# A change to a kernel

A Trainium2 kernel in raw Bass for eight cores. Each change is traced through the code before it is run; then its result is given, and at the end why.

## The inputs

From the reference program:

~~~python
D_MODEL = 1024
BATCH = 1
SEQ = 2048
DEPTH = 1
CHUNK = 64
Q_BLOCK = 128
D_MIX = D_MODEL
SB_HEAD_DIM = 64
SB_HEADS = (D_MIX // 2) // SB_HEAD_DIM
SB_W = SB_HEADS * SB_HEAD_DIM
MLA_V_DIM = 64
MLA_HEADS = (D_MIX - SB_W) // MLA_V_DIM
MLA_W = MLA_HEADS * MLA_V_DIM
MLA_NOPE_DIM = 64
MLA_ROPE_DIM = 32
MLA_QK_DIM = MLA_NOPE_DIM + MLA_ROPE_DIM
MLA_Q_RANK = (3 * D_MODEL) // 8
MLA_KV_RANK = D_MODEL // 4
ROPE_BASE = 10000.0
IN_SPLITS = (SB_W, SB_W, SB_W, MLA_Q_RANK, MLA_KV_RANK, MLA_ROPE_DIM)
D_IN = sum(IN_SPLITS)
D_FF = 4 * D_MODEL
LN_EPS = 1e-5
RMS_EPS = 1e-6
DEEPNORM_ALPHA = (2.0 * DEPTH) ** 0.25
DEEPNORM_BETA = (8.0 * DEPTH) ** -0.25
N_MOD = 6
kernel_name = "hybrid_sb_mla_deepnorm_adaln_block"
_drawn_inputs = setup_inputs
def setup_inputs(seed: int = 0) -> dict:
    key = jax.random.key(seed)
    ks = jax.random.split(key, 24)
    f32 = jnp.float32
    nrm = lambda k, shape, s: jax.random.normal(k, shape, f32) * s
    L, D = DEPTH, D_MODEL
    x = jax.random.normal(ks[0], (BATCH, SEQ, D), f32)
    c = jax.random.normal(ks[1], (BATCH, D), f32)
    ln_in_g = 1.0 + nrm(ks[2], (D,), 0.02)
    ln_in_b = nrm(ks[3], (D,), 0.02)
    w_ada = nrm(ks[4], (L, D, N_MOD * D), 0.1 * D ** -0.5)
    b_ada = nrm(ks[5], (L, N_MOD * D), 0.02)
    w_in_qk = nrm(ks[6], (L, D, 2 * SB_W), D ** -0.5)
    w_in_v = nrm(ks[7], (L, D, SB_W), D ** -0.5) * DEEPNORM_BETA
    w_in_lat = nrm(ks[8], (L, D, MLA_Q_RANK + MLA_KV_RANK + MLA_ROPE_DIM), D ** -0.5)
    w_in = jnp.concatenate([w_in_qk, w_in_v, w_in_lat], axis=-1)
    q_norm_g = 1.0 + nrm(ks[9], (L, MLA_Q_RANK), 0.02)
    kv_norm_g = 1.0 + nrm(ks[10], (L, MLA_KV_RANK), 0.02)
    w_uq = nrm(ks[11], (L, MLA_Q_RANK, MLA_HEADS * MLA_QK_DIM), MLA_Q_RANK ** -0.5)
    w_uk = nrm(ks[12], (L, MLA_KV_RANK, MLA_HEADS * MLA_NOPE_DIM), MLA_KV_RANK ** -0.5)
    w_uv = nrm(ks[13], (L, MLA_KV_RANK, MLA_HEADS * MLA_V_DIM), MLA_KV_RANK ** -0.5) * DEEPNORM_BETA
    w_ukv = jnp.concatenate([w_uk, w_uv], axis=-1)
    w_o = nrm(ks[14], (L, D_MIX, D), D_MIX ** -0.5) * DEEPNORM_BETA
    ln1_g = 1.0 + nrm(ks[15], (L, D), 0.02)
    ln1_b = nrm(ks[16], (L, D), 0.02)
    w_up = nrm(ks[17], (L, D, D_FF), D ** -0.5)
    w_down = nrm(ks[18], (L, D_FF, D), D_FF ** -0.5) * DEEPNORM_BETA
    ln2_g = 1.0 + nrm(ks[19], (L, D), 0.02)
    ln2_b = nrm(ks[20], (L, D), 0.02)
    return {"x": x, "c": c, "ln_in_g": ln_in_g, "ln_in_b": ln_in_b,
            "w_ada": w_ada, "b_ada": b_ada, "w_in": w_in,
            "q_norm_g": q_norm_g, "kv_norm_g": kv_norm_g, "w_uq": w_uq, "w_ukv": w_ukv,
            "w_o": w_o, "ln1_g": ln1_g, "ln1_b": ln1_b,
            "w_up": w_up, "w_down": w_down, "ln2_g": ln2_g, "ln2_b": ln2_b}
def setup_inputs(seed=0):
    import zlib
    import numpy as np
    out = dict(_drawn_inputs(seed))
    spreads = {}
    factors = {'ln_in_b': 2.769,
     'q_norm_g': 8.0,
     'kv_norm_g': 8.0,
     'w_uq': 3.2,
     'ln1_g': 2.744,
     'ln1_b': 2.737,
     'ln2_g': 2.84,
     'ln2_b': 2.95}
    for name, (base, spread) in spreads.items():
        noise = np.random.default_rng([zlib.crc32(name.encode()), seed]).standard_normal(out[name].shape)
        drawn = base * np.exp(spread * noise) if base else spread * noise
        out[name] = __import__('jax').numpy.asarray(drawn.astype(out[name].dtype))
    for name, factor in factors.items():
        out[name] = (out[name] * factor).astype(out[name].dtype)
    return out
~~~

## The kernel

This version passes the check below. Parts that the changes do not touch are left out, as marked.

~~~python
from contextlib import ExitStack
import numpy as np
import concourse.bass as bass
from concourse import mybir
ALU = mybir.AluOpType
ACT = mybir.ActivationFunctionType
AX = mybir.AxisListType
F32 = mybir.dt.float32
F32R = mybir.dt.float32r
CORES = 8
P = 128
SEQ = 2048
OWN = SEQ // CORES
D = 1024
KD = D // P
TG = 512
NG = SEQ // TG
TILES = SEQ // P
OT = OWN // P
HEADS = 8
HD = 64
ROPE = 32
QK = HD + ROPE
SBW = HEADS * HD
Q_RANK = 384
KV_RANK = 256
KQ = Q_RANK // P
KV = KV_RANK // P
LATW = KV_RANK + 2 * ROPE
# ... lines 30 to 37 left out
C_AT, LNG_AT, LNB_AT, LN1G_AT, LN1B_AT, ADA_AT, KVG_AT, QG_AT = 0, 8, 16, 24, 32, 40, 88, 90
CONST_COLS = 93
SHIFT1, SCALE1, GATE1, SHIFT2, SCALE2, GATE2 = range(6)
class Chain:
    def __init__(self, eng, sem):
        self.eng, self.sem, self.n = eng, sem, 0
    def step(self, instruction):
        self.n += 1
        instruction.then_inc(self.sem, 1)
        self.eng.wait_ge(self.sem, self.n)
class Scope:
# ... lines 49 to 57 left out
    def sb(self, name, shape, dtype=F32):
        return self.ctx.enter_context(self.nc.sbuf_tensor(f"{self.phase}_{name}", shape, dtype))
    def psum(self, name, shape):
        return self.ctx.enter_context(self.nc.psum_tensor(f"{self.phase}_{name}", shape, F32))
    def sem(self, name):
        self.sems.append(self.nc.alloc_semaphore(f"{self.phase}_{name}"))
        return self.sems[-1]
    def block(self):
        return self.ctx.enter_context(self.nc.Block())
def at_least(eng, sem, count):
    if count > 0:
        eng.wait_ge(sem, count)
def products(pe, out, wh, wl, xh, xl, first, last):
    pe.matmul(out, wh, xh, start=first, stop=False)
    pe.matmul(out, wl, xh, start=False, stop=False)
    return pe.matmul(out, wh, xl, start=False, stop=last)
def layer_norm_moments(nc, own, x, stats, moments):
    nc.vector.bn_stats(stats[:, 0, :], x[:, 0:512])
    own.step(nc.vector.bn_stats(stats[:, 1, :], x[:, 512:1024]))
    own.step(nc.vector.bn_aggr(moments, stats[:, :, :].rearrange("p a b -> p (a b)")))
def refine_rsqrt(nc, own, rstd, var, root, tmp):
    own.step(nc.vector.reciprocal(rstd, root))
    own.step(nc.vector.tensor_tensor(tmp, rstd, rstd, ALU.mult))
    own.step(nc.vector.scalar_tensor_tensor(out=tmp, in0=tmp, scalar=-0.5, in1=var, op0=ALU.mult, op1=ALU.mult))
    own.step(nc.vector.scalar_tensor_tensor(out=rstd, in0=tmp, scalar=1.5, in1=rstd, op0=ALU.add, op1=ALU.mult))
# ... lines 83 to 129 stand in the diff
            nc.scalar.activation(c_sig[:, :], cols[:, C_AT:C_AT + KD], ACT.Sigmoid).then_inc(c_sigmoid, 1)
            act.wait_ge(var_made, 1)
            nc.scalar.activation(root[:, :], var[:, :], ACT.Sqrt).then_inc(root_made, 1)
# ... lines 133 to 194 stand in the diff
    half, g = i // NG, NG - 1 - i % NG
    source = W["k"][4 * half:4 * half + 4, :, g * TG:(g + 1) * TG].rearrange("h p t -> p h t")
    eng.dma_start(stick_keys(R, i).bitcast(F32), source).then_inc(R["k_loaded"][i % 2], 16)
def phase_keys(nc, T, W, R, A):
    BANKS = 5
    JOBS = 20
    LAT, SBK, SBV, LATE = 0, 4, 8, 12
    OWN_G, OQ, OLAT, OPAIR, OROT, OWN_JOBS = NG, 0, 4, 6, 10, 12
# ... lines 203 to 217 stand in the diff
        lat_h, lat_l = (s.sb(n, [P, KV, TG], F32R) for n in ("lat_h", "lat_l"))
        keys = s.sb("keys", [P, 2, 2, TG], F32R)
        vals = s.sb("vals", [P, 2, HEADS, 2 * HD], F32R)
        rot = s.sb("rot", [3 * ROPE, TG], F32R)
        table = s.sb("table", [P, 4, 2 * ROPE])
        table_own = s.sb("table_own", [P, 2, OWN])
# ... lines 224 to 239 stand in the diff
        keys_stored = [s.sem(f"keys_stored{i}") for i in range(2)]
        vals_stored = [s.sem(f"vals_stored{i}") for i in range(2)]
        rot_stored = s.sem("rot_stored")
        dve_own = s.sem("dve_own")
        block = s.block()
        cols = R["cols"]
        FIRST = 4 + 4 + 2
        ADA = 4 * KD
# ... lines 248 to 270 left out
        def weight_raw(i):
            piece = raw[:, piece_of(i) % SLOTS, :]
            whole = 8 <= i < FIRST or i >= OWN_U
            return piece if whole else piece.rearrange("p (k n) -> p k n", k=KD)
# ... lines 275 to 320 left out
        def _(sp):
# ... lines 322 to 365 left out
            for g in range(NG):
# ... lines 367 to 376 left out
                last = g == NG - 1
# ... lines 378 to 416 left out
        def _(act):
            def weight_high(i):
                n = piece_of(i)
                act.wait_ge(raw_loaded[n % SLOTS], 16 * (n // SLOTS + 1))
                if OWN_Q <= i < OWN_C:
                    act.wait_ge(job_done, (NG - 1) * JOBS + SBV)
                elif OWN_C <= i < OWN_U:
                    act.wait_ge(job_done, (NG - 1) * JOBS + LATE)
                elif i >= OWN_U:
                    act.wait_ge(job_done, OWN_G * JOBS + OLAT)
                nc.scalar.activation(weight_target(i, True), weight_raw(i), ACT.Copy).then_inc(w_high, 1)
            def slice_high(g, k):
                act.wait_ge(turn_read, turn(g, k) + 1)
                if g and k == 0:
                    act.wait_ge(job_done, (g - 1) * JOBS + LATE)
                if g and k == KD:
                    act.wait_ge(job_done, g * JOBS)
                nc.scalar.activation(high_of(g, k), h_f[:, read(g, k) % F_RING, 0:columns_of(g)], ACT.Copy).then_inc(turn_high, 1)
            def rotary_high(g):
                u = turn(g, KD + KV)
                act.wait_ge(turned, u + 1)
# ... lines 438 to 440 left out
                nc.scalar.activation(rot[0:ROPE, :], flat, ACT.Copy).then_inc(turn_high, 1)
            def key_high(g, j):
                q = pair_slot(g, j)
                act.wait_ge(job_done, g * JOBS + j + 1)
                at_least(act, keys_stored[q % 2], 16 * (q // 2))
                nc.scalar.activation(keys[0:HD, q % 2, 0, :], ps[0:HD, j % BANKS, :], ACT.Copy)
                nc.scalar.activation(keys[HD:P, q % 2, 1, :], ps[HD:P, j % BANKS, :], ACT.Copy).then_inc(job_high, 1)
            def value_high(g, j):
                r = value_slot(g, j)
                act.wait_ge(job_done, g * JOBS + j + 1)
                at_least(act, vals_stored[r % 2], 16 * (r // 2))
                nc.scalar.activation(vals[:, r % 2, :, 0:HD], ps[:, j % BANKS, :].rearrange("p (h n) -> p h n", h=HEADS), ACT.Copy).then_inc(job_high, 1)
            def query_high(j):
                q = pair_slot(OWN_G, j)
                act.wait_ge(job_done, OWN_G * JOBS + j + 1)
                if j < OLAT:
                    act.wait_ge(keys_stored[q % 2], 16 * (q // 2))
                to = queries_at(j)
                for half in range(2):
                    rows = slice(half * HD, (half + 1) * HD)
                    other = slice((1 - half) * HD, (2 - half) * HD)
                    nc.scalar.activation(to[other, half, 0:OWN], ps[rows, j % BANKS, 0:OWN], ACT.Copy)
                    out = nc.scalar.activation(to[rows, half, 0:OWN], ps[rows, j % BANKS, 0:OWN], ACT.Copy)
                out.then_inc(job_high, 1)
            def squares(g, j, t, width):
# ... lines 466 to 486 stand in the diff
                    if j == SBV:
                        slice_high(g, KD)
                        slice_high(g, KD + 1)
                    value_high(g, j)
                    if j == SBV + 1:
                        rotary_high(g)
                    if g == NG - 1:
                        weight_high(OWN_Q + j - SBV)
# ... lines 495 to 515 left out
            for j in range(OROT, OWN_JOBS):
                r = value_slot(OWN_G, j)
                act.wait_ge(rot_made, j - OROT + 1)
                act.wait_ge(vals_stored[r % 2], 16 * (r // 2))
                nc.scalar.activation(vals[:, r % 2, 0:2, :].rearrange("p a b -> p (a b)"), junk[:, 0:OWN], ACT.Copy).then_inc(job_high, 1)
        @block.gpsimd
        def _(pool):
            def weight_low(i):
                pool.wait_ge(w_high, i + 1)
                nc.gpsimd.tensor_tensor(weight_target(i, False), weight_raw(i), weight_target(i, True).bitcast(F32), ALU.subtract).then_inc(w_low, 1)
# ... lines 526 to 533 stand in the diff
            for g in range(NG):
                slice_low(g, KD)
                slice_low(g, KD + 1)
                if g == NG - 1:
                    for i in range(OWN_Q, OWN_C):
                        weight_low(i)
                for k in range(KD):
                    slice_low(g + 1, k)
# ... lines 542 to 548 left out
        def _(dve):
            own = Chain(dve, dve_own)
            def slice_read(g, k):
                u, v = turn(g, k), read(g, k)
                dve.wait_ge(turned, u + 1)
                at_least(dve, turn_low, v - F_RING + 1)
                to = h_f[:, v % F_RING, 0:columns_of(g)]
                source = ps_t[:, u % 2, :, :].rearrange("p a b -> p (a b)")[:, 0:columns_of(g)]
                if k < KD:
                    step = nc.vector.tensor_scalar(to, source, R["g1"][:, k:k + 1], R["b1"][:, k:k + 1], ALU.mult, ALU.add)
                else:
                    gain = (QG_AT if g == OWN_G else KVG_AT) + k - KD
                    step = nc.vector.tensor_scalar(to, source, cols[:, gain:gain + 1], None, ALU.mult)
                step.then_inc(turn_read, 1)
            def rotary_low(g):
                u = turn(g, KD + KV)
                dve.wait_ge(turn_high, u + 1)
                nc.vector.tensor_tensor(rot[ROPE:2 * ROPE, :], ps_t[0:ROPE, u % 2, :, :].rearrange("p a b -> p (a b)"), rot[0:ROPE, :].bitcast(F32), ALU.subtract).then_inc(turn_read, 1)
            def latent_scale(g, width):
                own.step(nc.vector.tensor_scalar(lvar[:, :], ssq[:, :], 1.0 / width, RMS_EPS, ALU.mult, ALU.add))
                dve.sem_inc(lvar_made, 1)
                dve.wait_ge(lroot_made, g + 1)
                refine_rsqrt(nc, own, lrstd[:, :], lvar[:, :], lroot[:, :], tmp[:, :])
            def normalise_latents(g):
# ... lines 573 to 578 left out
                dve.sem_inc(latn_made, 1)
            def key_low(g, j):
                q = pair_slot(g, j)
                dve.wait_ge(job_high, g * JOBS + j + 1)
                nc.vector.tensor_tensor(keys[HD:P, q % 2, 0, :], ps[0:HD, j % BANKS, :], keys[0:HD, q % 2, 0, :].bitcast(F32), ALU.subtract)
                nc.vector.tensor_tensor(keys[0:HD, q % 2, 1, :], ps[HD:P, j % BANKS, :], keys[HD:P, q % 2, 1, :].bitcast(F32), ALU.subtract).then_inc(job_low, 1)
            def value_low(g, j):
                r = value_slot(g, j)
                dve.wait_ge(job_high, g * JOBS + j + 1)
                nc.vector.tensor_tensor(vals[:, r % 2, :, HD:2 * HD], ps[:, j % BANKS, :].rearrange("p (h n) -> p h n", h=HEADS), vals[:, r % 2, :, 0:HD].bitcast(F32), ALU.subtract).then_inc(job_low, 1)
            def query_low(j):
                to = queries_at(j)
                dve.wait_ge(job_high, OWN_G * JOBS + j + 1)
                for half in range(2):
                    rows = slice(half * HD, (half + 1) * HD)
# ... lines 594 to 597 left out
                out.then_inc(job_low, 1)
            def modulate(g, k):
                n = FIRST + g * KD + k
                dve.wait_ge(raw_loaded[n % SLOTS], 16 * (n // SLOTS + 1))
                if k == 0:
                    at_least(dve, mod_summed, g)
                    step = nc.vector.tensor_scalar(partial[:, :], raw[:, n % SLOTS, :], R["c_act"][:, 0:1], None, ALU.mult)
                else:
                    dve.wait_ge(ada_used, g * KD + k)
                    step = nc.vector.scalar_tensor_tensor(out=partial[:, :], in0=raw[:, n % SLOTS, :], scalar=R["c_act"][:, k:k + 1], in1=partial[:, :], op0=ALU.mult, op1=ALU.add)
                step.then_inc(ada_used, 1)
# ... lines 609 to 619 stand in the diff
                    dve.wait_ge(job_high, g * JOBS + LAT + t + 1)
# ... lines 621 to 626 stand in the diff
                    key_low(g, j)
                    for k in (j - SBK,) if g < NG - 1 else range(2 * (j - SBK), 2 * (j - SBK) + 2):
                        modulate(g, k)
                    t = j - SBK
                    if t < tiles:
                        dve.wait_ge(x_loaded[t], 16 * (g + 1))
                        layer_norm_moments(nc, own, x[:, t, :], stats, moments[:, t, :])
                own.step(nc.vector.tensor_scalar(var[:, :], moments[:, :, 1], LN_EPS, None, ALU.add))
                dve.sem_inc(var_made, 1)
                for j in range(SBV, LATE):
# ... lines 637 to 640 left out
                    if j == SBV + 1:
                        rotary_low(g)
                        dve.wait_ge(root_made, g + 1)
# ... lines 644 to 646 left out
                    if SBV < j < SBV + 3:
                        for t in (2 * (j - SBV) - 2, 2 * (j - SBV) - 1):
                            if t < tiles:
                                nc.vector.tensor_scalar(x[:, t, :], x[:, t, :], moments[:, t, 0:1], rstd[:, t:t + 1], ALU.subtract, ALU.mult).then_inc(xhat_made, 1)
# ... lines 651 to 653 left out
                dve.wait_ge(mod_summed, g + 1)
                m = 2 + g
                nc.vector.scalar_tensor_tensor(out=R["mod"][:, m, :], in0=ps_col[:, 0:KD], scalar=0.0 if m == SHIFT2 else 1.0, in1=cols[:, ADA_AT + m * KD:ADA_AT + (m + 1) * KD], op0=ALU.add, op1=ALU.add).then_inc(mod_taken, 1)
            dve.wait_ge(mod_taken, NG)
# ... lines 658 to 662 left out
            for t in range(OT):
                dve.wait_ge(job_high, OWN_G * JOBS + OLAT + t + 1)
# ... lines 665 to 673 left out
            dve.wait_ge(turn_low, read(OWN_G, KD + KQ))
            for j in range(OPAIR, OROT):
                query_low(j)
            for j in range(OROT, OWN_JOBS):
                r = value_slot(OWN_G, j)
                first, second = h_f[:, 0, 0:OWN], h_f[:, 1, 0:OWN]
                dve.wait_ge(job_done, OWN_G * JOBS + j + 1)
# ... lines 681 to 683 left out
                dve.sem_inc(rot_made, 1)
                dve.wait_ge(job_high, OWN_G * JOBS + j + 1)
                nc.vector.tensor_tensor(vals[:, r % 2, 2:4, :].rearrange("p a b -> p (a b)"), junk[:, 0:OWN], vals[:, r % 2, 0:2, :].rearrange("p a b -> p (a b)").bitcast(F32), ALU.subtract).then_inc(job_low, 1)
        @block.tensor
        def _(pe):
# ... lines 689 to 691 left out
            def turn_slice(g, k):
                at_least(pe, xhat_made, 4 * g if g < OWN_G else 4 * (NG - 1) + OT)
                to = turn_place(turn(g, k))
                for t in range(columns_of(g) // P):
                    mm = pe.transpose(to[:, t, :], x[:, t, k * P:(k + 1) * P], R["ident"][:, :])
                mm.then_inc(turned, 1)
            def turn_latents(g):
                pe.wait_ge(latn_made, g + 1)
                for k in range(KV):
                    to = turn_place(turn(g, KD + k))
                    for t in range(4):
                        mm = pe.transpose(to[:, t, :], lat[:, t, k * P:(k + 1) * P], R["ident"][:, :])
                    mm.then_inc(turned, 1)
            def turn_rotary(g):
                to = turn_place(turn(g, KD + KV))
                for t in range(4):
                    mm = pe.transpose(to[0:ROPE, t, :], lat[:, t, KV_RANK:KV_RANK + ROPE], R["ident"][:, :])
                mm.then_inc(turned, 1)
# ... lines 710 to 719 stand in the diff
                        if t == 0:
                            pe.wait_ge(turn_low, read(g, k) + 1)
                        mm = products(pe, out, h_h[:, k, rows], h_l[:, k, rows], wl_h[:, k, :], wl_l[:, k, :], k == 0, k == KD - 1)
                    mm.then_inc(job_done, 1)
                for m in range(4):
                    cs = slice(m * P, (m + 1) * P)
                    if g == 0:
                        pe.wait_ge(w_low, m + 1)
# ... lines 728 to 730 left out
                    mm.then_inc(job_done, 1)
                for t in range(4):
                    rows = slice(t * P, (t + 1) * P)
                    if g == 0:
                        pe.wait_ge(w_low, 8)
# ... lines 736 to 738 left out
                    mm.then_inc(job_done, 1)
# ... lines 740 to 743 left out
                if g == 0:
                    pe.wait_ge(w_low, FIRST)
                pe.wait_ge(turn_low, read(g, READS))
                for j in range(LATE, JOBS):
                    turn_slice(g + 1, j - LATE)
                    out = open_job(g, j)
                    for k in range(KV):
# ... lines 751 to 753 left out
                        else:
                            rows = slice(late(j) * P, (late(j) + 1) * P)
                            mm = products(pe, out, lat_h[:, k, rows], lat_l[:, k, rows], wu_h[:, k, SBW:2 * SBW], wu_l[:, k, SBW:2 * SBW], k == 0, k == KV - 1)
                    mm.then_inc(job_done, 1)
# ... lines 758 to 772 left out
            for t in range(OT):
                rows = slice(t * P, (t + 1) * P)
# ... lines 775 to 779 left out
            for k in range(KQ):
                to = turn_place(turn(OWN_G, KD + k))
# ... lines 782 to 798 left out
def phase_stick_breaking(nc, T, W, R, L, F):
# ... lines 800 to 806 left out
    with Scope(nc, "s") as s:
# ... lines 808 to 810 left out
        incl, rest, ident = (s.sb(n, [P, P], F32R) for n in ("incl", "rest", "ident"))
        zeros = s.sb("zeros", [P, TG], F32R)
# ... lines 813 to 828 left out
        const_loaded, const_made, zeros_made = s.sem("const_loaded"), s.sem("const_made"), s.sem("zeros_made")
# ... lines 830 to 851 left out
        def _(sp):
# ... lines 853 to 866 left out
            for i in range(3, 2 * NG):
                load_keys(i)
                load_values(i - 1)
                if i == 3:
                    sp.dma_start(L["krot"][0:3 * ROPE, :].bitcast(F32), W["rot"]).then_inc(l_loaded, 16)
                    for part in range(3):
                        rows = W["qr"][part // 2].rearrange("(h p) q -> p h q", p=ROPE)
# ... lines 874 to 918 left out
        def _(dve):
            dve.wait_ge(table_loaded, 32)
            for h in range(HEADS):
                step = nc.vector.tensor_copy(L["mq_r"][3 * ROPE:P, h, :], mask_q)
            step.then_inc(table_made, 1)
            dve.wait_ge(table_made, 2)
            for k in range(N + VALUES + 1):
# ... lines 926 to 947 left out
                if pair is not None:
                    dve.wait_ge(y_low_made, pair + 1)
                    first = pair % 2 * 2
                    for parity in range(2):
                        to = R["y"][parity * HD:(parity + 1) * HD, pair, :]
# ... lines 953 to 967 left out
        def _(pe):
# ... lines 969 to 982 left out
            def sums(n, triangle, done):
# ... lines 984 to 1031 left out
def phase_latent_attention(nc, W, R, L):
# ... lines 1033 to 1039 left out
    PER_HEAD = 6
# ... lines 1041 to 1045 left out
    with Scope(nc, "m") as s:
# ... lines 1047 to 1049 left out
        zeros = s.sb("zeros", [P, P], F32R)
        th = s.sb("th", [P, 2, TILES, OWN], F32R)
        tl = [R["hq"][:, :, :].rearrange("p a (b n) -> p (a b) n", b=2), s.sb("tl", [P, TILES, OWN], F32R)]
# ... lines 1053 to 1055 left out
        sums = s.sb("sums", [P, 2, 2, 4])
# ... lines 1057 to 1062 left out
        ps_t = s.psum("ps_t", [P, 2, 4, P])
# ... lines 1064 to 1068 left out
        turned, high_made, low_made = s.sem("turned"), s.sem("high_made"), s.sem("low_made")
# ... lines 1070 to 1122 left out
        def _(dve):
# ... lines 1124 to 1127 left out
            for k in range(END):
# ... lines 1129 to 1141 left out
                        out = nc.vector.tensor_scalar(diagonal[:, tile, :], R["ident"][:, :], inverse[:, tile:tile + 1], None, ALU.mult)
# ... lines 1143 to 1154 left out
                if late == 0 and 0 <= h < HEADS:
                    dve.wait_ge(y_low_made, h + 1)
                    own.step(nc.vector.tensor_tensor(y_sum[:, :], ps_y[0:HD, 0:OWN], y_low[:, :], ALU.add))
                    to = R["y"][(h % 2) * HD:(h % 2 + 1) * HD, 4 + h // 2, :]
                    nc.vector.tensor_tensor(to, ps_y[0:HD, OWN:2 * OWN], y_sum[:, :], ALU.mult).then_inc(y_made, 1)
        @block.tensor
        def _(pe):
            pe.wait_ge(zeros_made, 1)
            for k in range(END):
# ... lines 1164 to 1183 left out
                for at, (steps, blocks) in VALUES_AT.items():
# ... lines 1185 to 1187 left out
                    first, last = steps == 3, steps == PER_HEAD
# ... lines 1189 to 1202 left out
                            mm = pe.matmul(ps_y[0:HD, OWN + tile * P:OWN + (tile + 1) * P], R["ones"][:, 0:HD], diagonal[:, tile, :], start=True, stop=True)
# ... lines 1204 to 1206 left out
def phase_finish(nc, T, W, R, F, out):
    SLOTS = 2
# ... lines 1209 to 1211 left out
    F_RING = 3
    LAST = 3
    with Scope(nc, "f") as s:
# ... lines 1215 to 1219 left out
        rows = s.sb("rows", [P, 4, D])
        y_h, y_l = R["hq"][:, :, 0:OWN], R["hq"][:, :, OWN:2 * OWN]
        z = s.sb("z", [P, OT, D])
        h_h, h_l = (part[:, 0:KD * OWN].rearrange("p (k n) -> p k n", k=KD) for part in R["wk"])
        h_f = s.sb("h_f", [P, F_RING, OWN])
# ... lines 1225 to 1227 left out
        stats = s.sb("stats", [P, 2, 6])
        moments = s.sb("moments", [P, OT, 2])
        var, root, rstd, tmp = (s.sb(n, [P, OT]) for n in ("var", "root", "rstd", "tmp"))
        ps_d = s.psum("ps_d", [P, OT, D])
        ps_u = s.psum("ps_u", [P, 2, TG])
        ps_t = s.psum("ps_t", [P, 2, TG])
# ... lines 1234 to 1243 left out
        var_made, root_made, xhat_made = s.sem("var_made"), s.sem("root_made"), s.sem("xhat_made")
        turned, turn_high, turn_read, turn_low = (s.sem(n) for n in ("turned", "turn_high", "turn_read", "turn_low"))
# ... lines 1246 to 1417 left out
        def _(pe):
            for g, (gate, bank) in enumerate(((GATE1, ps_t), (GATE2, ps_u))):
                for k in range(KD):
                    column = R["mod"][:, gate, k:k + 1].to_broadcast([P, P])
# ... lines 1422 to 1443 left out
            pe.wait_ge(xhat_made, OT)
            for k in range(KD):
# ... lines 1446 to 1448 left out
                mm.then_inc(turned, 1)
            def up(f):
# ... lines 1451 to 1453 left out
                for k in range(KD):
                    if f == 0:
                        pe.wait_ge(turn_low, k + 1)
# ... lines 1457 to 1470 left out
                    for t in range(OT):
                        mm = down(f - 1, t)
                    mm.then_inc(down_done, 1)
            for t in range(OT):
                for f in range(FB - LAST, FB):
                    mm = down(f, t)
                mm.then_inc(tile_done, 1)
def build_program():
# ... lines 1479 to 1485 stand in the diff
        "chunk_of_key": (ROPE, SEQ), "sb_const": (P, 3 * P + 16),
    }
    T = {name: nc.dram_tensor(name, shape, F32, kind="ExternalInput").ap() for name, shape in shapes.items()}
    out = nc.dram_tensor("out", (OWN, D), F32, kind="ExternalOutput").ap()
    W = {
        "k": nc.dram_tensor("k_scratch", (2 * HEADS, P, SEQ), F32).ap(),
        "v": nc.dram_tensor("v_scratch", (2, SEQ, HEADS * P), F32).ap(),
        "q": nc.dram_tensor("q_scratch", (2 * HEADS, P, 2 * OWN), F32).ap(),
        "qr": nc.dram_tensor("qr_scratch", (2, HEADS * ROPE, OWN), F32).ap(),
        "xo": nc.dram_tensor("xo_scratch", (OWN, D), F32).ap(),
        "rot": nc.dram_tensor("rot_scratch", (3 * ROPE, SEQ), F32).ap(),
    }
    with Scope(nc, "r") as r:
        R = {
            "cols": r.sb("cols", [P, CONST_COLS]), "ident": r.sb("ident", [P, P]), "ones": r.sb("ones", [P, P]),
            "c_act": r.sb("c_act", [P, KD]), "mod": r.sb("mod", [P, 6, KD]),
            "g1": r.sb("g1", [P, KD]), "b1": r.sb("b1", [P, KD]), "g2": r.sb("g2", [P, KD]), "b2": r.sb("b2", [P, KD]),
        }
        R["wk"] = [r.sb(f"wk{i}", [P, KD * LATW], F32R) for i in range(2)]
        R["hq"] = r.sb("hq", [P, KD, TG], F32R)
        latent_weights = [part[:, :].rearrange("p (k n) -> p k n", k=KD) for part in R["wk"]]
        R["k_loaded"], R["q_loaded"] = [r.sem(f"k_loaded{i}") for i in range(2)], r.sem("q_loaded")
        stored = r.sem("stored")
        with Scope(nc, "a") as a:
# ... lines 1510 to 1515 stand in the diff
        F = {"stored": stored, "down_raw": r.sb("down_raw", [P, 2, 2, D])}
        with Scope(nc, "l") as l:
            L = {"kv": l.sb("kv", [P, 2, SEQ], F32R), "mq": l.sb("mq", [P, HEADS, 2 * OWN], F32R), "mq_r": l.sb("mq_r", [P, HEADS, OWN], F32R), "krot": l.sb("krot", [P, SEQ], F32R)}
            phase_stick_breaking(nc, T, W, R, L, F)
            phase_latent_attention(nc, W, R, L)
        phase_finish(nc, T, W, R, F, out)
    return nc
# ... lines 1523 to 1526 left out
    return np.concatenate([cos, cos], axis=1), np.concatenate([-sin, sin], axis=1)
# ... lines 1528 to 1533 left out
    own = np.stack([np.tile(cos[tokens].T, (4, 1)), np.tile(sin[tokens].T, (4, 1))], axis=1)
# ... lines 1535 to 1539 left out
    sb = np.concatenate([p[:, None] >= p[None, :], p[:, None] < p[None, :], np.eye(P), strict], axis=1)
    made = {"rope_keys": keys, "rope_own": own, "mask_own": mask_own, "chunk_of_key": chunk_of_key, "sb_const": sb, "ident": np.eye(P)}
    return {name: np.ascontiguousarray(a.astype(np.float32)) for name, a in made.items()}
def kernel(x, c, ln_in_g, ln_in_b, w_ada, b_ada, w_in, q_norm_g, kv_norm_g, w_uq, w_ukv, w_o, ln1_g, ln1_b, w_up, w_down, ln2_g, ln2_b):
    from concourse.bass_utils import run_bass_kernel_spmd
    x0 = np.ascontiguousarray(x[0])
    w = np.ascontiguousarray(w_in[0])
    at = 3 * SBW + Q_RANK
    rot = at + KV_RANK
    half = ROPE // 2
    w_lat = np.concatenate([w[:, at:rot + ROPE], w[:, rot + half:rot + ROPE], w[:, rot:rot + half]], axis=1)
    uq = np.asarray(w_uq[0]).reshape(Q_RANK, HEADS, QK)
    swapped = np.concatenate([uq[:, :, HD + half:], uq[:, :, HD:HD + half]], axis=2)
# ... lines 1553 to 1560 stand in the diff
    shared = {name: np.ascontiguousarray(a) for name, a in shared.items()}
    inputs = []
    for core in range(CORES):
        mine = dict(shared)
        mine["x_own"] = np.ascontiguousarray(x0[core::CORES])
        mine.update(core_constants(core))
        inputs.append(mine)
    done = run_bass_kernel_spmd(build_program(), inputs, core_ids=list(range(CORES)))
    y = np.stack([done.results[core]["out"] for core in range(CORES)], axis=1)
    return y.reshape(1, SEQ, D)
~~~

## The check

Each version is built for the chip and then run in the instruction-level simulator with its race detector on. The run must end, and the outputs must be finite and agree with the reference within bounds. A version can fail by a data race, a semaphore race, a deadlock, NaN or inf, wrong values, a read of memory that it has not written, or a refusal by the build. The simulator fills memory that was never written with NaN and refuses most reads of bytes that still belong to an earlier tile.

## Change 1, to the kernel above

~~~diff
--- before.py
+++ after.py
@@ -83,47 +83,53 @@
 def key_columns(T, i):
     return T["w_in"].rearrange("(k p) n -> p k n", p=P)[:, :, SBW + i * P:SBW + (i + 1) * P]
 def phase_begin(nc, T, R, A):
-    SLOTS = 8
-    PER_MOD = SLOTS // 2
-    DIRECT = 2
+    ROWS = KD
+    SUMMED = 5
+    AHEAD = 2
+    F_RING = A["h_f"].shape[1]
     with Scope(nc, "b") as s:
-        raw = s.sb("raw", [P, SLOTS, 2, D])
+        ada = s.sb("ada", [P, KD, ROWS, 2, P])
         lat_raw = s.sb("lat_raw", [P, KD, LATW])
-        partial = s.sb("partial", [P, 2, D])
+        partial = s.sb("partial", [P, 2, 2, P])
         zeros = s.sb("zeros", [P, P])
         c_sig = s.sb("c_sig", [P, KD])
         c_act = R["c_act"]
         stats = s.sb("stats", [P, 2, 6])
         moments = s.sb("moments", [P, 4, 2])
         var, root, rstd, tmp = (s.sb(n, [P, 4]) for n in ("var", "root", "rstd", "tmp"))
-        ps_col = s.psum("ps_col", [P, 512])
+        gain0, bias0, shift = (s.sb(n, [P, KD]) for n in ("gain0", "bias0", "shift"))
+        x, h_f, h_h, h_l = A["x"], A["h_f"], A["h_h"], R["hq"]
+        ps, ps_t = A["ps"], A["ps_t"]
+        sums = [A["ps_col"], A["ps"][:, 4, :]]
         const_loaded = s.sem("const_loaded")
         x_loaded = [s.sem(f"x_loaded{t}") for t in range(4)]
-        raw_loaded = [s.sem(f"raw_loaded{i}") for i in range(SLOTS)]
+        ada_loaded = [s.sem(f"ada_loaded{j}") for j in range(KD)]
         lat_loaded = [s.sem(f"lat_loaded{m}") for m in range(2)]
         c_sigmoid, c_made, ones_set = s.sem("c_sigmoid"), s.sem("c_made"), s.sem("ones_set")
-        var_made, root_made = s.sem("var_made"), s.sem("root_made")
-        partial_made, mod_summed = s.sem("partial_made"), s.sem("mod_summed")
+        var_made, root_made, xhat_made = s.sem("var_made"), s.sem("root_made"), s.sem("xhat_made")
+        partial_made, mod_summed, mod_taken = s.sem("partial_made"), s.sem("mod_summed"), s.sem("mod_taken")
         lat_high, lat_low = s.sem("lat_high"), s.sem("lat_low")
         dve_own = s.sem("dve_own")
+        turned, turn_read, turn_high, turn_low = (A[n] for n in ("turned", "turn_read", "turn_high", "turn_low"))
+        raw, raw_loaded, w_high, w_low = A["raw"], A["raw_loaded"], A["w_high"], A["w_low"]
         block = s.block()
         cols = R["cols"]
         def lat_rows(m):
             return slice(m * (KD // 2), (m + 1) * (KD // 2))
+        def weight_raw(i):
+            return raw[:, i, :].rearrange("p (k n) -> p k n", k=KD)
         @block.sync
         def _(sp):
             sp.dma_start(cols[:, :], T["cols"]).then_inc(const_loaded, 16)
             sp.dma_start(R["ident"][:, :], T["ident"]).then_inc(const_loaded, 16)
             for t in range(4):
-                sp.dma_start(A["x"][:, t, :], T["x"][t * P:(t + 1) * P, :]).then_inc(x_loaded[t], 16)
-            for n in range(SLOTS):
-                m, k = n // 4, n % 4 * 2
-                rows = T["w_ada"].rearrange("(p k) n -> p k n", k=KD)[:, k:k + 2, m * D:(m + 1) * D]
-                sp.dma_start(raw[:, n, :, :], rows).then_inc(raw_loaded[n], 16)
+                sp.dma_start(x[:, t, :], T["x"][t * P:(t + 1) * P, :]).then_inc(x_loaded[t], 16)
             for m in range(2):
                 sp.dma_start(lat_raw[:, lat_rows(m), :], T["w_lat"].rearrange("(k p) n -> p k n", p=P)[:, lat_rows(m), :]).then_inc(lat_loaded[m], 16)
-            for i, loaded in enumerate(A["raw_loaded"]):
-                sp.dma_start(A["raw"][:, i, :].rearrange("p (k n) -> p k n", k=KD), key_columns(T, i)).then_inc(loaded, 16)
+            for j in range(KD):
+                sp.dma_start(ada[:, j, :, :, :].rearrange("p r m f -> p (r m f)"), T["ada_first"][j]).then_inc(ada_loaded[j], 16)
+            for i, loaded in enumerate(raw_loaded):
+                sp.dma_start(weight_raw(i), key_columns(T, i)).then_inc(loaded, 16)
         @block.scalar
         def _(act):
             act.wait_ge(const_loaded, 32)
@@ -133,62 +139,108 @@
             for m in range(2):
                 act.wait_ge(lat_loaded[m], 16)
                 nc.scalar.activation(A["wl_h"][:, lat_rows(m), :], lat_raw[:, lat_rows(m), :], ACT.Copy).then_inc(lat_high, 1)
+            def weight_high(i):
+                act.wait_ge(raw_loaded[i], 16)
+                nc.scalar.activation(A["wk_h"][:, :, i * P:(i + 1) * P], weight_raw(i), ACT.Copy).then_inc(w_high, 1)
+            for k in range(KD):
+                act.wait_ge(turn_read, k + 1)
+                nc.scalar.activation(h_h[:, k, :], h_f[:, k % F_RING, :], ACT.Copy).then_inc(turn_high, 1)
+                if k >= KD - 2:
+                    weight_high(k - KD + 2)
         @block.gpsimd
         def _(pool):
             nc.gpsimd.memset(R["ones"][:, :], 1.0)
             nc.gpsimd.memset(zeros[:, :], 0.0).then_inc(ones_set, 1)
-            pool.wait_ge(lat_high, 1)
-            nc.gpsimd.tensor_tensor(A["wl_l"][:, lat_rows(0), :], lat_raw[:, lat_rows(0), :], A["wl_h"][:, lat_rows(0), :].bitcast(F32), ALU.subtract).then_inc(lat_low, 1)
+            for m in range(2):
+                pool.wait_ge(lat_high, m + 1)
+                nc.gpsimd.tensor_tensor(A["wl_l"][:, lat_rows(m), :], lat_raw[:, lat_rows(m), :], A["wl_h"][:, lat_rows(m), :].bitcast(F32), ALU.subtract).then_inc(lat_low, 1)
+            for k in range(KD):
+                pool.wait_ge(turn_high, k + 1)
+                nc.gpsimd.tensor_tensor(h_l[:, k, :], h_f[:, k % F_RING, :], h_h[:, k, :].bitcast(F32), ALU.subtract).then_inc(turn_low, 1)
         @block.vector
         def _(dve):
             own = Chain(dve, dve_own)
             dve.wait_ge(const_loaded, 32)
             dve.wait_ge(c_sigmoid, 1)
             nc.vector.tensor_tensor(c_act[:, :], cols[:, C_AT:C_AT + KD], c_sig[:, :], ALU.mult).then_inc(c_made, 1)
+            scale_bias, shift_bias = cols[:, ADA_AT + KD:ADA_AT + 2 * KD], cols[:, ADA_AT:ADA_AT + KD]
+            own.step(nc.vector.tensor_scalar(shift[:, :], scale_bias, 1.0, None, ALU.add))
+            nc.vector.tensor_tensor(gain0[:, :], shift[:, :], cols[:, LNG_AT:LNG_AT + KD], ALU.mult)
+            own.step(nc.vector.tensor_tensor(bias0[:, :], shift[:, :], cols[:, LNB_AT:LNB_AT + KD], ALU.mult))
+            own.step(nc.vector.tensor_tensor(bias0[:, :], bias0[:, :], shift_bias, ALU.add))
             for t in range(4):
                 dve.wait_ge(x_loaded[t], 16)
-                layer_norm_moments(nc, own, A["x"][:, t, :], stats, moments[:, t, :])
+                layer_norm_moments(nc, own, x[:, t, :], stats, moments[:, t, :])
             nc.vector.tensor_scalar(var[:, :], moments[:, :, 1], LN_EPS, None, ALU.add).then_inc(var_made, 1)
+            def sum_rows(j):
+                dve.wait_ge(ada_loaded[j], 16)
+                to = partial[:, j % 2, :, :]
+                own.step(nc.vector.tensor_scalar(to, ada[:, j, 0, :, :], c_act[:, 0:1], None, ALU.mult))
+                for r in range(1, SUMMED):
+                    step = nc.vector.scalar_tensor_tensor(out=to, in0=ada[:, j, r, :, :], scalar=c_act[:, r:r + 1], in1=to, op0=ALU.mult, op1=ALU.add)
+                    if r + 1 < SUMMED:
+                        own.step(step)
+                step.then_inc(partial_made, 1)
+            def modulation(j):
+                dve.wait_ge(mod_summed, j + 1)
+                shift_sum, scale_sum = sums[j % 2][:, j:j + 1], sums[j % 2][:, KD + j:KD + j + 1]
+                nc.vector.tensor_scalar(R["g1"][:, j:j + 1], scale_sum, cols[:, LNG_AT + j:LNG_AT + j + 1], gain0[:, j:j + 1], ALU.mult, ALU.add)
+                own.step(nc.vector.tensor_tensor(shift[:, j:j + 1], shift_sum, bias0[:, j:j + 1], ALU.add))
+                own.step(nc.vector.scalar_tensor_tensor(out=R["b1"][:, j:j + 1], in0=scale_sum, scalar=cols[:, LNB_AT + j:LNB_AT + j + 1], in1=shift[:, j:j + 1], op0=ALU.mult, op1=ALU.add))
+                dve.sem_inc(mod_taken, 1)
             dve.wait_ge(var_made, 1)
             dve.wait_ge(root_made, 1)
             refine_rsqrt(nc, own, rstd[:, :], var[:, :], root[:, :], tmp[:, :])
             for t in range(4):
-                nc.vector.tensor_scalar(A["x"][:, t, :], A["x"][:, t, :], moments[:, t, 0:1], rstd[:, t:t + 1], ALU.subtract, ALU.mult)
-            for n in range(DIRECT, SLOTS):
-                m, k = n // PER_MOD, n % PER_MOD * 2
-                dve.wait_ge(raw_loaded[n], 16)
-                for b in range(2):
-                    if b == 0 and n in (DIRECT, PER_MOD):
-                        own.step(nc.vector.tensor_scalar(partial[:, m, :], raw[:, n, 0, :], c_act[:, k:k + 1], None, ALU.mult))
-                    else:
-                        own.step(nc.vector.scalar_tensor_tensor(out=partial[:, m, :], in0=raw[:, n, b, :], scalar=c_act[:, k + b:k + b + 1], in1=partial[:, m, :], op0=ALU.mult, op1=ALU.add))
-                if n % PER_MOD == PER_MOD - 1:
-                    dve.sem_inc(partial_made, 1)
-            dve.wait_ge(mod_summed, 1)
-            nc.vector.tensor_tensor(R["mod"][:, SHIFT1, :], ps_col[:, 0:KD], cols[:, ADA_AT:ADA_AT + KD], ALU.add)
-            own.step(nc.vector.scalar_tensor_tensor(out=R["mod"][:, SCALE1, :], in0=ps_col[:, KD:2 * KD], scalar=1.0, in1=cols[:, ADA_AT + KD:ADA_AT + 2 * KD], op0=ALU.add, op1=ALU.add))
-            nc.vector.tensor_tensor(R["g1"][:, :], R["mod"][:, SCALE1, :], cols[:, LNG_AT:LNG_AT + KD], ALU.mult)
-            own.step(nc.vector.tensor_tensor(R["b1"][:, :], R["mod"][:, SCALE1, :], cols[:, LNB_AT:LNB_AT + KD], ALU.mult))
-            own.step(nc.vector.tensor_tensor(R["b1"][:, :], R["b1"][:, :], R["mod"][:, SHIFT1, :], ALU.add))
-            dve.wait_ge(lat_high, 2)
-            nc.vector.tensor_tensor(A["wl_l"][:, lat_rows(1), :], lat_raw[:, lat_rows(1), :], A["wl_h"][:, lat_rows(1), :].bitcast(F32), ALU.subtract).then_inc(lat_low, 1)
+                nc.vector.tensor_scalar(x[:, t, :], x[:, t, :], moments[:, t, 0:1], rstd[:, t:t + 1], ALU.subtract, ALU.mult).then_inc(xhat_made, 1)
+            sum_rows(0)
+            for k in range(KD):
+                if k + 1 < KD:
+                    sum_rows(k + 1)
+                modulation(k)
+                dve.wait_ge(turned, k + 1)
+                at_least(dve, turn_low, k - F_RING + 1)
+                nc.vector.tensor_scalar(h_f[:, k % F_RING, :], ps_t[:, k % 2, :, :].rearrange("p a b -> p (a b)"), R["g1"][:, k:k + 1], R["b1"][:, k:k + 1], ALU.mult, ALU.add).then_inc(turn_read, 1)
+            for i in range(2):
+                dve.wait_ge(w_high, i + 1)
+                nc.vector.tensor_tensor(A["wk_l"][:, :, i * P:(i + 1) * P], weight_raw(i), A["wk_h"][:, :, i * P:(i + 1) * P].bitcast(F32), ALU.subtract).then_inc(w_low, 1)
         @block.tensor
         def _(pe):
             pe.wait_ge(ones_set, 1)
-            pe.matmul(ps_col[:, 0:2 * KD], zeros[:, :], zeros[:, 0:2 * KD], start=True, stop=False, skip_group_check=True)
-            def add(m, features, column, last):
-                for j in range(KD):
-                    mm = pe.matmul(ps_col[:, m * KD + j:m * KD + j + 1], features[:, j * P:(j + 1) * P], column, start=False, stop=last, skip_group_check=True)
-                return mm
+            for bank in sums:
+                pe.matmul(bank[:, 0:2 * KD], zeros[:, :], zeros[:, 0:2 * KD], start=True, stop=False, skip_group_check=True)
+            def add(j, m, features, column, last):
+                return pe.matmul(sums[j % 2][:, m * KD + j:m * KD + j + 1], features, column, start=False, stop=last, skip_group_check=True)
+            def latents(k):
+                pe.wait_ge(turn_low, k + 1)
+                if k == 0:
+                    pe.wait_ge(lat_low, 2)
+                for t in range(4):
+                    rows = slice(t * P, (t + 1) * P)
+                    mm = products(pe, ps[:, t, 0:LATW], h_h[:, k, rows], h_l[:, k, rows], A["wl_h"][:, k, :], A["wl_l"][:, k, :], k == 0, k == KD - 1)
+                    if k == KD - 1:
+                        mm.then_inc(A["job_done"], 1)
+            pe.wait_ge(const_loaded, 32)
+            pe.wait_ge(xhat_made, 4)
             pe.wait_ge(c_made, 1)
-            for n in range(DIRECT):
-                pe.wait_ge(raw_loaded[n], 16)
-                for b in range(2):
-                    add(0, raw[:, n, b, :], R["c_act"][:, 2 * n + b:2 * n + b + 1], False)
-            for m in range(2):
-                pe.wait_ge(partial_made, m + 1)
-                mm = add(m, partial[:, m, :], R["ones"][:, 0:1], True)
-            mm.then_inc(mod_summed, 1)
+            for j in range(KD):
+                at_least(pe, turn_read, j - 1)
+                for t in range(4):
+                    mm = pe.transpose(ps_t[:, j % 2, t, :], x[:, t, j * P:(j + 1) * P], R["ident"][:, :])
+                mm.then_inc(turned, 1)
+                pe.wait_ge(ada_loaded[j], 16)
+                at_least(pe, mod_taken, j - 1)
+                for r in range(SUMMED, ROWS):
+                    for m in range(2):
+                        add(j, m, ada[:, j, r, m, :], c_act[:, r:r + 1], False)
+                if j >= AHEAD:
+                    latents(j - AHEAD)
+                pe.wait_ge(partial_made, j + 1)
+                for m in range(2):
+                    mm = add(j, m, partial[:, j % 2, m, :], R["ones"][:, 0:1], True)
+                mm.then_inc(mod_summed, 1)
+            for k in range(KD - AHEAD, KD):
+                latents(k)
 def stick_keys(R, i):
     return R["wk"][i % 2][:, 0:SEQ].rearrange("p (h t) -> p h t", h=4)
 def load_stick_keys(eng, W, R, i):
@@ -203,15 +255,15 @@
     TURNS = KD + KV + 1
     READS = KD + KV
     SLOTS = 2
-    F_RING = 3
+    F_RING = A["h_f"].shape[1]
     with Scope(nc, "k") as s:
         x = A["x"]
         wl_h, wl_l = A["wl_h"], A["wl_l"]
-        wk_h, wk_l, wv_h, wv_l = (s.sb(n, [P, KD, SBW], F32R) for n in ("wk_h", "wk_l", "wv_h", "wv_l"))
+        wk_h, wk_l = A["wk_h"], A["wk_l"]
+        wv_h, wv_l = (s.sb(n, [P, KD, SBW], F32R) for n in ("wv_h", "wv_l"))
         wu_h, wu_l = (s.sb(n, [P, KV, 2 * SBW], F32R) for n in ("wu_h", "wu_l"))
         partial = s.sb("partial", [P, D])
-        h_h, h_l = s.sb("h_h", [P, KD, TG], F32R), R["hq"]
-        h_f = s.sb("h_f", [P, F_RING, TG])
+        h_h, h_l, h_f = A["h_h"], R["hq"], A["h_f"]
         lat = s.sb("lat", [P, 4, LATW])
         own_lat = lat[:, :, :].rearrange("p a b -> p (a b)")
         junk = s.sb("junk", [P, Q_RANK])
@@ -224,16 +276,14 @@
         stats = s.sb("stats", [P, 2, 6])
         moments = s.sb("moments", [P, 4, 2])
         var, root, rstd, tmp, ssq, lvar, lroot, lrstd = (s.sb(n, [P, 4]) for n in ("var", "root", "rstd", "tmp", "ssq", "lvar", "lroot", "lrstd"))
-        ps = s.psum("ps", [P, BANKS, TG])
-        ps_t = s.psum("ps_t", [P, 2, 4, P])
-        ps_col = s.psum("ps_col", [P, 512])
+        ps, ps_t, ps_col = A["ps"], A["ps_t"], A["ps_col"]
         x_loaded = [s.sem(f"x_loaded{t}") for t in range(4)]
         raw, raw_loaded = A["raw"], A["raw_loaded"]
         table_loaded, own_loaded, x_stored = s.sem("table_loaded"), s.sem("own_loaded"), s.sem("x_stored")
-        w_high, w_low = s.sem("w_high"), s.sem("w_low")
+        w_high, w_low = A["w_high"], A["w_low"]
         ada_used, mod_summed, mod_taken = s.sem("ada_used"), s.sem("mod_summed"), s.sem("mod_taken")
-        turned, turn_read, turn_high, turn_low = (s.sem(n) for n in ("turned", "turn_read", "turn_high", "turn_low"))
-        job_done, job_high, job_low = s.sem("job_done"), s.sem("job_high"), s.sem("job_low")
+        turned, turn_read, turn_high, turn_low = (A[n] for n in ("turned", "turn_read", "turn_high", "turn_low"))
+        job_done, job_high, job_low = A["job_done"], s.sem("job_high"), s.sem("job_low")
         var_made, root_made, xhat_made = s.sem("var_made"), s.sem("root_made"), s.sem("xhat_made")
         lvar_made, lroot_made, latn_made = s.sem("lvar_made"), s.sem("lroot_made"), s.sem("latn_made")
         rot_made = s.sem("rot_made")
@@ -466,21 +516,18 @@
                 act.wait_ge(job_done, g * JOBS + j + 1)
                 at_least(act, job_high, g * JOBS + j)
                 nc.scalar.activation(junk[:, 0:width], ps[:, j % BANKS, 0:width], ACT.Square, accum_out=ssq[:, t:t + 1]).then_inc(job_high, 1)
-            for k in range(KD):
-                slice_high(0, k)
-                if k % 2 == 1:
-                    weight_high(k // 2)
             for g in range(NG):
                 for t in range(4):
                     squares(g, LAT + t, t, KV_RANK)
                     if g == 0:
-                        weight_high(4 + t)
+                        weight_high(2 + t)
                 act.wait_ge(lvar_made, g + 1)
                 nc.scalar.activation(lroot[:, :], lvar[:, :], ACT.Sqrt).then_inc(lroot_made, 1)
                 for j in range(SBK, SBV):
                     key_high(g, j)
                     if g == 0 and j < SBK + 2:
-                        weight_high(8 + j - SBK)
+                        weight_high(6 + 2 * (j - SBK))
+                        weight_high(7 + 2 * (j - SBK))
                 act.wait_ge(var_made, g + 1)
                 nc.scalar.activation(root[:, :], var[:, :], ACT.Sqrt).then_inc(root_made, 1)
                 for j in range(SBV, LATE):
@@ -526,8 +573,6 @@
             def slice_low(g, k):
                 pool.wait_ge(turn_high, turn(g, k) + 1)
                 nc.gpsimd.tensor_tensor(low_of(g, k), h_f[:, read(g, k) % F_RING, 0:columns_of(g)], high_of(g, k).bitcast(F32), ALU.subtract).then_inc(turn_low, 1)
-            for k in range(KD):
-                slice_low(0, k)
             pool.wait_ge(w_low, 4)
             for i in range(4, FIRST):
                 weight_low(i)
@@ -609,11 +654,6 @@
             def weight_low(i):
                 dve.wait_ge(w_high, i + 1)
                 nc.vector.tensor_tensor(weight_target(i, False), weight_raw(i), weight_target(i, True).bitcast(F32), ALU.subtract).then_inc(w_low, 1)
-            for k in range(KD):
-                slice_read(0, k)
-                if k >= 3 and k % 2 == 1:
-                    weight_low(k // 2 - 1)
-            weight_low(3)
             for g in range(NG):
                 tiles = 4 if g + 1 < NG else OT
                 for t in range(4):
@@ -621,6 +661,8 @@
                     if t == 0:
                         at_least(dve, turned, turn(g, 0))
                     nc.vector.tensor_copy(lat[:, t, :], ps[:, (LAT + t) % BANKS, 0:LATW]).then_inc(job_low, 1)
+                    if g == 0 and t < 2:
+                        weight_low(2 + t)
                 dve.wait_ge(job_low, g * JOBS + SBK)
                 normalise_latents(g)
                 for j in range(SBK, SBV):
@@ -710,10 +752,8 @@
             def open_job(g, j):
                 at_least(pe, job_low, g * JOBS + j - BANKS + 1)
                 return ps[:, j % BANKS, :]
-            for k in range(KD):
-                turn_slice(0, k)
             for g in range(NG):
-                for t in range(4):
+                for t in range(4 if g else 0):
                     rows = slice(t * P, (t + 1) * P)
                     out = open_job(g, LAT + t)[:, 0:LATW]
                     for k in range(KD):
@@ -1479,7 +1519,7 @@
     nc = bass.Bass("TRN2", target_bir_lowering=False)
     shapes = {
         "x": (SEQ, D), "x_own": (OWN, D), "cols": (P, CONST_COLS), "ident": (P, P),
-        "w_ada": (D, 6 * D), "w_in": (D, 3 * SBW + Q_RANK + KV_RANK + ROPE), "w_lat": (D, LATW),
+        "w_ada": (D, 6 * D), "ada_first": (KD, P, 2 * D), "w_in": (D, 3 * SBW + Q_RANK + KV_RANK + ROPE), "w_lat": (D, LATW),
         "w_uq": (Q_RANK, 1024), "w_ukv": (KV_RANK, 2 * SBW), "w_o": (D, D), "w_up": (D, D_FF), "w_down": (D_FF, D),
         "ln_in_g": (1, D), "ln_in_b": (1, D), "ln1_g": (1, D), "ln1_b": (1, D), "ln2_g": (1, D), "ln2_b": (1, D),
         "rope_keys": (P, TILES, 2 * ROPE), "rope_own": (P, 2, OWN), "mask_own": (ROPE, OWN),
@@ -1510,6 +1550,11 @@
             A = {"x": a.sb("x", [P, 4, D]), "wl_h": latent_weights[0], "wl_l": latent_weights[1]}
             A["raw"] = a.sb("raw", [P, 2, D])
             A["raw_loaded"] = [a.sem(f"raw_loaded{i}") for i in range(2)]
+            A["wk_h"], A["wk_l"] = (a.sb(n, [P, KD, SBW], F32R) for n in ("wk_h", "wk_l"))
+            A["h_h"], A["h_f"] = a.sb("h_h", [P, KD, TG], F32R), a.sb("h_f", [P, 3, TG])
+            A["ps"], A["ps_t"], A["ps_col"] = a.psum("ps", [P, 5, TG]), a.psum("ps_t", [P, 2, 4, P]), a.psum("ps_col", [P, TG])
+            for name in ("turned", "turn_read", "turn_high", "turn_low", "w_high", "w_low", "job_done"):
+                A[name] = a.sem(name)
             phase_begin(nc, T, R, A)
             phase_keys(nc, T, W, R, A)
         R["y"] = r.sb("y", [P, KD, OWN])
@@ -1553,8 +1598,9 @@
     uq_laid = np.concatenate([uq[:, :, :HD].reshape(Q_RANK, -1), uq[:, :, HD:].reshape(Q_RANK, -1), swapped.reshape(Q_RANK, -1)], axis=1)
     cols = np.concatenate([c[0].reshape(P, KD), by_partition(ln_in_g), by_partition(ln_in_b), by_partition(ln1_g[0]), by_partition(ln1_b[0]),
                            by_partition(b_ada[0]), by_partition(kv_norm_g[0]), by_partition(q_norm_g[0])], axis=1)
+    ada_first = np.asarray(w_ada[0])[:, :2 * D].reshape(P, KD, 2, KD, P).transpose(3, 0, 1, 2, 4).reshape(KD, P, 2 * D)
     shared = {
-        "x": x0, "cols": cols, "w_ada": w_ada[0], "w_in": w, "w_lat": w_lat, "w_uq": uq_laid, "w_ukv": w_ukv[0], "w_o": w_o[0],
+        "x": x0, "cols": cols, "w_ada": w_ada[0], "ada_first": ada_first, "w_in": w, "w_lat": w_lat, "w_uq": uq_laid, "w_ukv": w_ukv[0], "w_o": w_o[0],
         "w_up": w_up[0], "w_down": w_down[0], "ln_in_g": ln_in_g.reshape(1, D), "ln_in_b": ln_in_b.reshape(1, D),
         "ln1_g": ln1_g, "ln1_b": ln1_b, "ln2_g": ln2_g, "ln2_b": ln2_b,
     }
~~~

### Trace

1. The diff, hunk by hunk.
 - `phase_begin` is rewritten. `ada` replaces its local `raw`, `partial` shrinks, and `ps`, bank 4 of it, `ps_t` and `ps_col` come from `A`. Group 0's eight slices, the latent products and key weights 0 and 1 now run here.
 - `phase_keys` takes `wk_h`, `wk_l`, `h_h`, `h_f`, three PSUM tensors and seven semaphores from `A`.
 - ACT loses `slice_high(0,k)`; weights 2..5 move into `squares`, and 6..9 into the first two key jobs.
 - Pool loses `slice_low(0,k)`. DVE loses `slice_read(0,k)`; weights 2 and 3 move into the latent copies. PE loses `turn_slice(0,k)` and group 0's latent products.
 - `build_program` and the host add `ada_first` and the entries of `A`.

2. Space. PSUM: 5 + 2 + 1 = 8 banks, all in `A`, with no local tensor left in either phase. SBUF while `b` is live, per partition: R holds 1,748 + 20,480 + 16,384 = 38,612 bytes. A holds 16,384 + 8,192 + 32,768 + 16,384 + 6,144 = 79,872. b holds 65,536 + 10,240 + 2,048 and under 1 KiB of small tiles, about 78,600. The total is near 197,100 against roughly 212,992 usable (the Trainium skill's SBUF page: 224 less 16 KiB). In `k`, buffers only change owner.

3. Does `ada_first` carry the right elements? `reshape(P, KD, 2, KD, P).transpose(3, 0, 1, 2, 4)` gives [j, p, r, m, f]; a row of 8·2·128 = 2,048 matches `2 * D`. Weight row is p·8+r, and `c[0].reshape(P, KD)` puts c[p·8+r] at `c_act[p, r]`. `ada[:, j, r, m, :]` against `c_act[:, r:r+1]` gives output feature j·128+f in column m·8+j. Rows 0..4 go through `partial` and `ones`, rows 5..7 directly, so each row counts once.

4. Is the new algebra equal? gain0 = (1+sb)·lng and bias0 = (1+sb)·lnb + shb. g1 = scale_sum·lng + gain0; b1 = scale_sum·lnb + (shift_sum + bias0). Both match the removed formulas. `shift` is reused as scratch only after gain0 and bias0 have been made, and each dependent read follows an `own.step`. `R["mod"]` columns SHIFT1 and SCALE1 are no longer written; the printed readers use GATE1 and GATE2, and the slices use g1 and b1.

5. PSUM accumulation. Each sums bank gets one zeroing `start=True` over 16 columns, then `start=False` adds, so no later start clears it within this phase. Latents use banks 0..3 of `ps`, 1,280 bytes each, `start` only at k=0 of each bank, `stop` at k=7. Transposes go to the two `ps_t` banks. No two open groups share a bank.

6. Can DVE read a sums bank while PE writes it? At j=2, `at_least(pe, mod_taken, j - 1)` needs 1, set after `modulation(0)`; at j=7 it needs 6, set after `modulation(5)`. The g1 read has no increment of its own, but two stepped DVE operations follow it before `dve.sem_inc(mod_taken, 1)`, and the Trainium skill gives this engine a strict FIFO queue. For `ps_t`, j=2 waits `turn_read` 1, j=7 waits 6. Those banks are protected.

7. Rings. `partial[j % 2]` is rewritten by `sum_rows(2)` only after `modulation(0)` waited `mod_summed` 1, which follows PE's last read of it. `h_f` slot 0 is rewritten at k=3 after `turn_low` 1; Pool's subtraction itself followed ACT's `turn_high`, so both readers are past. At k=7 the wait is 5, slice 4's last reader, slot 1.

8. Could the first phase deadlock? DVE reaches `xhat_made` 4 without PE. PE j=0 and j=1 need `partial_made` 1 and 2; `sum_rows(0)` and `sum_rows(1)` precede `modulation(0)`. PE j=2 calls `latents(0)`, needing `turn_low` 1: DVE's slice 0 needs only `mod_summed` 1 and `turned` 1. Pool first needs `lat_high` 2, which ACT raises after the root, independent of PE. At j=7, `latents(5)` needs slice 5, whose `modulation(5)` needs `mod_summed` 6, from j=5. The tail `latents(6)` and `latents(7)` follow `mod_summed` 8. All close.

9. Producers of operands: PE waits `const_loaded` 32 for `ident`, `c_made` for `c_act`, `ones_set`, `ada_loaded[j]` and `lat_low` 2. Pool touches only SBUF, as required of an engine without PSUM access. `wk_l` parts 0 and 1 are made on DVE after `w_high` 1 and 2.

10. Semaphore values entering `phase_keys`: turned, turn_read, turn_high and turn_low are 8 each; w_high and w_low 2; job_done 4 from the four last latent products. The removed blocks would have supplied eight of each turn count and four jobs. `job_high`, `job_low` and `xhat_made` start local at 0: `squares` and the lat copies still raise the first two to 4, and group 1 still waits `xhat_made` 4, made in g=0. The next read, number 8, takes slot 2 of the ring and needs `turn_low` 6. Counts continue exactly.

11. Weight order on ACT: 2,3,4,5, then 6,7 at j=4 and 8,9 at j=5. Can this stall? After `squares` t=0 comes `weight_high(2)`; DVE copies t=0 on `job_high` 1, then `weight_low(2)` on `w_high` 3. Next t=1 and weight 3 raise `w_low` to 4, releasing Pool for 4..9. Piece 4 reuses piece 2's slot, which DVE frees without needing squares 2. The SP load lines and `piece_of` are left out.

12. The later positions: PE job 4 needs `w_low` 1, so `key_high(0,4)` proceeds, then weights 6 and 7, whose slots Pool frees by lowering 4 and 5. Job 5 needs `w_low` 2 and `job_low` 1; `key_high(0,5)` then lets weights 8 and 9 run. DVE stands at `modulate(0,0)` for piece 10, which needs slot 0 freed from weight 8 by Pool, not by DVE. PE's value jobs need `w_low` 8, from Pool after weights 6 and 7. No cycle appears. `w_low` has two incrementing engines, but Pool waits for 4 first, so the increments are ordered.

13. Phase boundary: PE's job 4 restarts bank 4, last read by `modulation(7)`. DVE's own `turn_read` 8 follows that, ACT and Pool follow it, and `latents(7)` on PE waits `turn_low` 8, so PE is already behind the read. The Scope exit lines are left out.

14. Weighing: the riskiest new access is the doubled sums bank inside `ps`, closed by the `mod_taken` wait and by `turn_low` 8 before the last latents. The remaining doubt is the unseen SP order of piece loads. The forecast is that the version passes.

Verdict before the run: it passes the check (chance of passing: 85 in 100).

### Result

The version passed the check. It also gave the right result on a Trainium2 chip.

## Why change 1 passed

A near version failed with a data race:

~~~text
PsumBankConflict: PSUM bank conflict (core 0): DVE READ(a_ps_col) and the earlier PE WRITE(a_ps_col) both use PSUM bank 7, partitions 0-31, and nothing orders them: the earlier instruction is PE instruction #23 and engine DVE is only synchronized with PE instructions through #13.
Prior Instruction I-353 :  PE Matmult out=[dt.float32@a_ps_col_set+9:[[512, 128], [1, 1]]] in=[dt.float32@r_c_act_set+7:[[8, 128], [1, 1]], dt.float32@b_ada_set+3968:[[16384, 128], [1, 128]]] start_tensor_calc=False stop_tensor_calc=False tile_size=(128, 128) tile_position=(0, 0) 
[cut]
~~~

From that version to this one (the hunks that bear on the fault; one other is left out):

~~~diff
--- before.py
+++ after.py
@@ -100,5 +100,6 @@
         gain0, bias0, shift = (s.sb(n, [P, KD]) for n in ("gain0", "bias0", "shift"))
         x, h_f, h_h, h_l = A["x"], A["h_f"], A["h_h"], R["hq"]
-        ps, ps_t, ps_col = A["ps"], A["ps_t"], A["ps_col"]
+        ps, ps_t = A["ps"], A["ps_t"]
+        sums = [A["ps_col"], A["ps"][:, 4, :]]
         const_loaded = s.sem("const_loaded")
         x_loaded = [s.sem(f"x_loaded{t}") for t in range(4)]
@@ -107,5 +108,5 @@
         c_sigmoid, c_made, ones_set = s.sem("c_sigmoid"), s.sem("c_made"), s.sem("ones_set")
         var_made, root_made, xhat_made = s.sem("var_made"), s.sem("root_made"), s.sem("xhat_made")
-        partial_made, mod_summed = s.sem("partial_made"), s.sem("mod_summed")
+        partial_made, mod_summed, mod_taken = s.sem("partial_made"), s.sem("mod_summed"), s.sem("mod_taken")
         lat_high, lat_low = s.sem("lat_high"), s.sem("lat_low")
         dve_own = s.sem("dve_own")
@@ -183,8 +184,9 @@
             def modulation(j):
                 dve.wait_ge(mod_summed, j + 1)
-                shift_sum, scale_sum = ps_col[:, j:j + 1], ps_col[:, KD + j:KD + j + 1]
+                shift_sum, scale_sum = sums[j % 2][:, j:j + 1], sums[j % 2][:, KD + j:KD + j + 1]
                 nc.vector.tensor_scalar(R["g1"][:, j:j + 1], scale_sum, cols[:, LNG_AT + j:LNG_AT + j + 1], gain0[:, j:j + 1], ALU.mult, ALU.add)
                 own.step(nc.vector.tensor_tensor(shift[:, j:j + 1], shift_sum, bias0[:, j:j + 1], ALU.add))
                 own.step(nc.vector.scalar_tensor_tensor(out=R["b1"][:, j:j + 1], in0=scale_sum, scalar=cols[:, LNB_AT + j:LNB_AT + j + 1], in1=shift[:, j:j + 1], op0=ALU.mult, op1=ALU.add))
+                dve.sem_inc(mod_taken, 1)
             dve.wait_ge(var_made, 1)
             dve.wait_ge(root_made, 1)
@@ -206,7 +208,8 @@
         def _(pe):
             pe.wait_ge(ones_set, 1)
-            pe.matmul(ps_col[:, 0:2 * KD], zeros[:, :], zeros[:, 0:2 * KD], start=True, stop=False, skip_group_check=True)
+            for bank in sums:
+                pe.matmul(bank[:, 0:2 * KD], zeros[:, :], zeros[:, 0:2 * KD], start=True, stop=False, skip_group_check=True)
             def add(j, m, features, column, last):
-                return pe.matmul(ps_col[:, m * KD + j:m * KD + j + 1], features, column, start=False, stop=last, skip_group_check=True)
+                return pe.matmul(sums[j % 2][:, m * KD + j:m * KD + j + 1], features, column, start=False, stop=last, skip_group_check=True)
             def latents(k):
                 pe.wait_ge(turn_low, k + 1)
@@ -227,4 +230,5 @@
                 mm.then_inc(turned, 1)
                 pe.wait_ge(ada_loaded[j], 16)
+                at_least(pe, mod_taken, j - 1)
                 for r in range(SUMMED, ROWS):
                     for m in range(2):
~~~

The easiest place to break is the sums bank: PE adds slice j+1's modulation columns while DVE still reads slice j's. The rule, from the PSUM skill page and the message, is that PE and DVE may not touch one bank and quadrant unordered, even at different columns.

In the passing version `sums = [A["ps_col"], A["ps"][:, 4, :]]` puts even slices in bank 7 and odd ones in bank 4. While `modulation(0)` reads bank 7, PE's slice 1 writes bank 4. PE returns to bank 7 at j=2, after `at_least(pe, mod_taken, j - 1)` has required 1; `dve.sem_inc(mod_taken, 1)` follows the stepped reads in `modulation(0)`. At j=7 the wait is 6, raised after `modulation(5)`.

The near version had one bank and no `mod_taken`. Its message names a PE matmul into `a_ps_col_set+9`, with weights at `ada` offset 3968 and `c_act` column 7. 3968 is 1·2048 + 7·256 + 1·128, so this is slice 1, row 7, scale column 8+1. The printed part of the message does not show the DVE instruction, but its count places the read in `modulation(0)`. Slice 1's four transposes and six direct adds end at PE instruction #23, so #13 is slice 0's last add, which raises `mod_summed` to 1, and `modulation(0)` waits for no more than that. At j=1 PE's `turn_read` wait is 0 and the direct adds need no partial sum, so once `ada_loaded[1]` had come nothing held them back until DVE had read.

The trace in hindsight. The forecast was right. Step 6 decided it, with the `mod_taken` values 1 at j=2 and 6 at j=7; step 14 named the same access as the riskiest. Recounted: SBUF about 197,092 bytes, eight PSUM banks, ring waits 1 and 5, inherited counts 8, 2 and 4. Steps 10 to 12 rested partly on `piece_of`, `read` and the SP load order, which are left out, and step 13 on the Scope exit. The result settles those doubts for the simulator, and the chip run gave right values.

To carry over. When one engine accumulates successive slices into a PSUM bank that another reads slice by slice, check by bank, not column, that each write waits for the previous reader of that bank. With two alternating banks, check the wait for the reader two slices back.
